# A change to a kernel

A Trainium2 kernel in raw Bass. Each change is traced through the code before it is run; then its result is given, and at the end why.

## The inputs

From the reference program:

~~~python
D_MODEL = 1024
BATCH = 1
SEQ = 512
DEPTH = 2
DEC_BATCH = 8
DEC_SEQ = 4
PAST_LEN = 4096
PAGE_SIZE = 128
HEAD_SIZE = 64
N_HEADS = D_MODEL // HEAD_SIZE
D_RWKV = N_HEADS * HEAD_SIZE
D_CONV = D_MODEL // 2
CONV_WIDTH = 31
LORA_DECAY = 64
LORA_ICLR = 64
LORA_GATE = 128
D_FF = 2816
SHIFT_W = 3 * D_RWKV + LORA_DECAY + LORA_ICLR + LORA_GATE
IN_W = SHIFT_W + 2 * D_CONV + 2 * D_MODEL
NORM_EPS = 1e-6
GN_EPS = 64e-5
LN_EPS = 1e-5
kernel_name = "rwkv7_conformer_conv_gated_hybrid_step"
_drawn_inputs = setup_inputs
def setup_inputs(seed: int = 0) -> dict:
    key = jax.random.key(seed)
    ks = iter(jax.random.split(key, 40))
    nrm = lambda shape, s: jax.random.normal(next(ks), shape, jnp.float32) * s
    gain = lambda shape: 1.0 + nrm(shape, 0.02)
    L, D, F, DA, DC = DEPTH, D_MODEL, D_FF, D_RWKV, D_CONV
    w0_base = jnp.linspace(-6.0, -1.0, DA, dtype=jnp.float32)
    return {
        'x_prompt': nrm((BATCH, SEQ, D), 1.0),
        'x_sample': nrm((DEC_BATCH, DEC_SEQ, D), 1.0),
        'state_wkv': nrm((L, DEC_BATCH, N_HEADS, HEAD_SIZE, HEAD_SIZE), 0.3),
        'state_shift': nrm((L, DEC_BATCH, D), 1.0),
        'state_conv': nrm((L, DEC_BATCH, CONV_WIDTH - 1, DC), 0.5),
        'ffn1_norm': gain((L, D)),
        'ffn1_w_gate': nrm((L, D, F), D ** -0.5),
        'ffn1_w_up': nrm((L, D, F), D ** -0.5),
        'ffn1_w_down': nrm((L, F, D), F ** -0.5),
        'mix_norm': gain((L, D)),
        'w_in': nrm((L, D, IN_W), D ** -0.5),
        'mu': jax.random.uniform(next(ks), (L, SHIFT_W), jnp.float32),
        'w0': w0_base[None, :] + nrm((L, DA), 0.1),
        'w_decay_up': nrm((L, LORA_DECAY, DA), 0.5 * LORA_DECAY ** -0.5),
        'a0': nrm((L, DA), 0.1),
        'w_iclr_up': nrm((L, LORA_ICLR, DA), 0.5 * LORA_ICLR ** -0.5),
        'w_gate_up': nrm((L, LORA_GATE, DA), LORA_GATE ** -0.5),
        'k_k': 0.85 + nrm((L, DA), 0.02),
        'k_a': gain((L, DA)),
        'r_k': nrm((L, N_HEADS, HEAD_SIZE), 0.1),
        'ln_x_g': gain((L, DA)),
        'ln_x_b': nrm((L, DA), 0.02),
        'conv_w': nrm((L, CONV_WIDTH, DC), CONV_WIDTH ** -0.5),
        'conv_b': nrm((L, DC), 0.02),
        'conv_ln_g': gain((L, DC)),
        'conv_ln_b': nrm((L, DC), 0.02),
        'w_conv_out': nrm((L, DC, D), DC ** -0.5),
        'w_out': nrm((L, D, D), D ** -0.5),
        'ffn2_norm': gain((L, D)),
        'ffn2_w_gate': nrm((L, D, F), D ** -0.5),
        'ffn2_w_up': nrm((L, D, F), D ** -0.5),
        'ffn2_w_down': nrm((L, F, D), F ** -0.5),
        'final_norm': gain((D,)),
    }
def setup_inputs(seed=0):
    import zlib
    import numpy as np
    out = dict(_drawn_inputs(seed))
    spreads = {}
    factors = {'ffn1_norm': 3.51,
     'ln_x_g': 30.956,
     'ln_x_b': 29.409,
     'conv_b': 3.168,
     'conv_ln_g': 20.618,
     'conv_ln_b': 20.585,
     'ffn2_norm': 5.147,
     'final_norm': 7.484,
     'r_k': 2.758}
    for name, (base, spread) in spreads.items():
        noise = np.random.default_rng([zlib.crc32(name.encode()), seed]).standard_normal(out[name].shape)
        drawn = base * np.exp(spread * noise) if base else spread * noise
        out[name] = __import__('jax').numpy.asarray(drawn.astype(out[name].dtype))
    for name, factor in factors.items():
        out[name] = (out[name] * factor).astype(out[name].dtype)
    return out
~~~

## The kernel

This version passes the check below. Parts that the changes do not touch are left out, as marked.

~~~python
from contextlib import ExitStack
import numpy as np
import concourse.bass as bass
# ... lines 4 to 9 stand in the diff
D = 1024
KT = D // 128
TP = 512
NB, NT = 8, 4
TS = NB * NT
T = TP + TS
TH = T + NB
N = 64
NH = D // N
DFF = 2816
FT = DFF // 128
DC = 512
CT = DC // 128
CW = 31
HIST = CW - 1
C = 64
NC = TP // C
PAIRS = NH // 2
LEVELS = 6
# ... lines 29 to 39 left out
Q_FFN1 = 0
Q_LORA = Q_FFN1 + FT
Q_CONV = Q_LORA + 1
Q_PAIR = Q_CONV + CT
Q_LATE = Q_PAIR + 2 * PAIRS
Q_OUT = Q_LATE + KT
Q_FFN2 = Q_OUT + KT // 2
Q_ALL = Q_FFN2 + FT
# ... lines 48 to 51 left out
class Steps:
    def __init__(self, sem, units, names, credit=2):
        self.sem, self.units, self.names, self.credit = sem, units, list(names), credit
    def after(self, l, unit, name):
        n = len(self.names)
        return (l * self.units + unit + self.credit) * n + self.names.index(name) + 1
def build(nc, xt, par, fnorm, shf, cs, s_in, wr, wpa, wpb, wl, wd, consts,
          y_out, wkvp_out, shift_out, convp_out, wkvs_out, convs_out):
    ctx = ExitStack()
    with ctx:
        def sb(name, shape):
            return ctx.enter_context(nc.sbuf_tensor(name, shape, F32))
        def sem(name):
            return ctx.enter_context(nc.semaphore(name))
# ... lines 66 to 73 stand in the diff
        shf_sb = sb("shf_sb", [128, L, KT, NB])
# ... lines 75 to 80 stand in the diff
        mask8 = K[:, K_MASK:K_MASK + 128]
        lev = K[:, K_LEV:K_LEV + LEVELS * C].rearrange("p (l t) -> p l t", l=LEVELS)
        i64 = K[:, K_I64:K_I64 + C]
        scan_keep = K[:, K_SCAN:K_SCAN + TP]
        eps_norm, eps_gn, eps_ln = (K[:, K_EPS + i:K_EPS + i + 1] for i in range(3))
        def P(name, i=0):
            return par_sb[:, bass.ds(COL[name] + i, 1)]
        class Take:
            def __init__(self, start):
                self.at = start
            def __call__(self, *dims):
                n = int(np.prod(dims))
                v = arena[:, self.at:self.at + n]
                self.at += n
                assert self.at <= 36896, self.at
                if len(dims) == 1:
                    return v
                names = "abcd"[:len(dims)]
# ... lines 99 to 107 stand in the diff
        UP = take(CT, HIST + TP)
        US = take(CT, NB, HIST + NT)
        DW = take(CT, T)
        SQT = take(PAIRS, 6, TS)
        SX = take(PAIRS, 3, TS)
        shared = take.at
        Y3 = take(3, TH + 1)
        D3 = take(3, T)
        LW, A, CC, PP, KQ, KK, KP, T1 = (take(T) for _ in range(8))
        GT, GA, GG, BON = take(T), take(T), take(T), take(T)
        PEND = take(NC)
        BK, BKH, ZV, AR, BKT, W = (take(NC, 128) for _ in range(6))
        GM = take(2, NC, 128)
        ML = [take(2, NC, C) for _ in range(2)]
        U, XI, AS = (take(2, NC // 2, C) for _ in range(3))
# ... lines 123 to 125 left out
        take = Take(shared)
        SS, M1, M2 = take(N, N), take(N, N), take(N, N)
        QA, QB = take(D), take(D)
        QT = take(6, NT, N)
        SA, SY, YT = take(N), take(NT, N), take(D)
        YF, YD, YR = take(PAIRS, TS), take(PAIRS, TS), take(PAIRS, TS)
        GB, OB = [take(T) for _ in range(2)], [take(T) for _ in range(2)]
        LQ = [D3[:, 0], D3[:, 1], KK, KP]
        CG = [KK, KP]
        def slots(x):
            return x.rearrange("p (e q) (s t) -> p e (q s) t", q=2, s=2)
        def tokens(x):
            return x[:, 0:TP].rearrange("p (e q t) -> p e q t", q=2, t=C)
        def bank2(s, n):
            return PS[:, 2 * s:2 * s + 2, 0:n]
        def two(a):
            return a.rearrange("p (a b) -> p a b", a=2)
        const_load, par_load, x_load = sem("const_load"), sem("par_load"), sem("x_load")
        ring_load = [sem(f"ring_load{i}") for i in range(2)]
        d_load = [sem(f"d_load{i}") for i in range(2)]
        mix_load, s_load = sem("mix_load"), sem("s_load")
        out_done, conv_out_done = sem("out_done"), sem("conv_out_done")
        q_put, q_got, y_put, y_got, s_out = (sem(n) for n in ("q_put", "q_got", "y_put", "y_got", "s_out"))
        gemm = Steps(sem("gemm_done"), 2 * Q_ALL, ["tile"], 4)
        xdone = Steps(sem("x_updated"), 3, [f"m{m}" for m in range(KT)], 1)
        norm_a = Steps(sem("norm_act"), 3, [f"sq{k}" for k in range(KT)] + ["rt"])
# ... lines 152 to 157 stand in the diff
        lora_a = Steps(sem("lora_act"), 1, ["y0", "y1", "tanh", "xa", "sg"])
        lora_g = Steps(sem("lora_pool"), 1, [f"d{i}{j}" for i in range(2) for j in range(3)])
        lora_v = Steps(sem("lora_dve"), 1, ["x0", "x1"])
        glu_a = Steps(sem("glu_act"), CT, ["sig"])
        glu_v = Steps(sem("glu_dve"), CT, ["u0", "u1", "us"])
        tap_v = Steps(sem("conv_tap"), CW, [f"{s}{c}" for c in range(CT) for s in "ps"])
        cln_p = Steps(sem("conv_ln_pe"), 1, ["mean", "var"])
        cln_a = Steps(sem("conv_ln_act"), 1, [f"sq{c}" for c in range(CT)] + ["rt"] + [f"out{c}" for c in range(CT)])
        cln_v = Steps(sem("conv_ln_dve"), 1, [f"dc{c}" for c in range(CT)] + ["ri"] + [f"n{c}" for c in range(CT)])
        fp = Steps(sem("front_pe"), PAIRS, ["kk", "dec", "gate", "icl", "g0", "tb", "g1", "tz", "bon"])
        fa = Steps(sem("front_act"), PAIRS, ["y0", "sqk", "rtk", "y1", "lw", "y2", "gt", "a", "p", "ip",
                                             "pw", "zv", "ga", "tb", "tz"])
        fg = Steps(sem("front_pool"), PAIRS, [f"d{i}{j}" for i in range(3) for j in range(3)]
                   + ["s_kk", "s_r", "s_v", "s_kp", "s_b", "s_gt", "s_ga"])
        fv = Steps(sem("front_dve"), PAIRS, ["x0", "inv0", "inv", "kk", "x1", "c", "x2", "t1", "kp", "b",
                                             "bk_b", "bk_k", "pend", "ar_a", "ar_0", "ar_r", "hat", "rk",
                                             "g0", "g1", "bon", "gg"])
        bon_g = Steps(sem("bonus_pool"), PAIRS, ["s"])
        hp = Steps(sem("head_norm_pe"), PAIRS, ["mean", "var"])
        ha = Steps(sem("head_norm_act"), PAIRS, ["sq", "rt"])
        hv = Steps(sem("head_norm_dve"), PAIRS, ["dc", "ri", "gn", "gnb", "ob", "z"])
        bp = Steps(sem("back_pe"), PAIRS, ["x0"] + [f"{s}{i}" for i in range(1, LEVELS) for s in "azt"][:-1]
                   + [f"{s}_{c}" for c in range(NC) for s in ("x", "sa", "s", "y")])
        bg = Steps(sem("back_pool"), PAIRS, [f"ml{i}" for i in range(1, LEVELS)])
        bv = Steps(sem("back_dve"), PAIRS,
                   ["m0l", "m0", "u0"] + [f"{s}{i}" for i in range(1, LEVELS) for s in "ux"][:-1]
                   + [f"{s}_{c}" for c in range(NC) for s in ("sa", "sl", "sh")])
        ba = Steps(sem("back_act"), PAIRS, ["x0"] + [f"a{i}" for i in range(1, LEVELS)]
                   + [f"{s}_{c}" for c in range(NC) for s in ("xs", "y")])
        late_a = Steps(sem("late_act"), KT, ["gb"])
        late_v = Steps(sem("late_dve"), KT, ["ob", "zp", "zs"])
        zero_g = Steps(sem("zeros_pool"), 1, ["y", "up", "zv", "s0"])
        sp_p = Steps(sem("sample_pe"), 1, ["tq0", "tq1", "ty", "mean", "var"])
        sp_a = Steps(sem("sample_act"), 1, ["qa", "qb", "yf", "sq", "rt"])
        SCAN = ["m", "sa", "u", "o", "v", "y", "r"]
        sp_v = Steps(sem("sample_dve"), NT, SCAN)
        sp_g = Steps(sem("sample_pool"), NT, ["sw", "vk"])
# ... lines 195 to 203 stand in the diff
            for s in ALL_STEPS[which]:
                eng.sem_inc(s.sem, len(s.names) * s.credit)
        def alone(eng):
            eng.sem_inc(waits_met, 1)
        def tile_after(l, q, half):
# ... lines 209 to 215 stand in the diff
            sp.dma_start(K[:, :], consts).then_inc(const_load, 16)
            sp.dma_start(X[:, :, :], xt).then_inc(x_load, 16)
            sp.dma_start(fn_sb[:, :], fnorm).then_inc(const_load, 16)
# ... lines 219 to 230 stand in the diff
                    for b in range(2):
# ... lines 232 to 244 stand in the diff
                ffn_loads(l, 0, Q_FFN1, 0)
                load_ring(l, Q_LORA, 0, wr_at(l, Q_LORA))
                sp.wait_ge(xdone.sem, xdone.after(l, 0, f"m{KT - 1}"))
                sp.dma_start(US.rearrange("p a b c -> p (a b c)"),
                             cs[bass.ds(l, 1)].rearrange("a p n -> p (a n)")).then_inc(mix_load, 16)
                with sp.Fori(0, CT // 2) as j:
                    for b in range(2):
                        load_ring(l, Q_CONV + b, j, wr_at(l, Q_CONV + b + 2 * j))
                sp.wait_ge(zero_g.sem, zero_g.after(l, 0, "zv"))
                sp.wait_ge(glu_v.sem, glu_v.after(l, CT - 1, "us"))
# ... lines 255 to 269 left out
                for i in range(6):
                    if i == 4:
                        sp.wait_ge(sp_a.sem, sp_a.after(l, 0, "qb"))
                    rows = QA[TS * i:TS * i + TS] if i < 4 else QB[TS * (i - 4):TS * (i - 4) + TS]
# ... lines 274 to 303 left out
        def _(pool):
# ... lines 305 to 357 left out
            def scan_step(l, t):
                pool.wait_ge(sp_v.sem, sp_v.after(l, t, "m"))
                pool.tensor_tensor(SS, SS, QT[:, 0, bass.ds(t, 1), :].broadcast_to([128, N, N]), ALU.mult
                                   ).then_inc(sp_g.sem, 1)
                pool.wait_ge(sp_v.sem, sp_v.after(l, t - 1, "v"))
# ... lines 363 to 369 stand in the diff
                pool.memset(UP[:, :, 0:HIST], 0.0).then_inc(zero_g.sem, 1)
                pool.memset(slots(ZV)[:, :, 0:4:3, :], 0.0).then_inc(zero_g.sem, 1)
                pool.memset(S0, 0.0).then_inc(zero_g.sem, 1)
                for i in range(2):
                    pool.wait_ge(lora_a.sem, lora_a.after(l, 0, f"y{i}"))
                    pool.wait_ge(zero_g.sem, zero_g.after(l, 0, "y"))
                    diff(l, lora_g, 0, i, Y3[:, i, :], D3[:, i, :])
                first_pair(l)
                with pool.Fori(0, PAIRS - 1) as p:
                    step_of_pairs(l, p)
                last_pair(l)
                pool.wait_ge(q_got, l * NB * 16 + NB * 16)
# ... lines 382 to 387 stand in the diff
            def tile(out, w, rhs, n, kt=KT):
                for half in range(2):
                    for k in range(kt):
                        last = pe.matmul(out[:, half, :], w[:, k, :], rhs[:, k, half * n:half * n + n],
                                         start=(k == 0), stop=(k == kt - 1))
                return last
            def norm(l, i):
                pe.wait_ge(xdone.sem, xdone.after(l, i - 1, "m4"))
                for k in range(KT):
                    pe.wait_ge(norm_a.sem, norm_a.after(l, i, f"sq{k}"))
                    for half in range(2):
# ... lines 399 to 421 stand in the diff
                pe.wait_ge(ring_load[Q_LORA % 2], ring_value(l, Q_LORA))
                for i in range(2):
                    tile(bank2(i, TH // 2), ring[Q_LORA % 2][:, i], H, TH // 2).then_inc(gemm.sem, 1)
            def conv_in(l):
                alone(pe)
                with pe.Fori(0, CT // 2) as j:
                    for b in range(2):
                        q = Q_CONV + b
                        pe.wait_ge(ring_load[q % 2], ring_value(l, q, j))
                        if b == 0:
                            pe.wait_ge(lora_a.sem, lora_a.after(l, 0, "y1"))
                        pe.wait_ge(glu_v.sem, glu_v.after(l, 2 * j + b - 2, "us"))
                        tile(bank2(2 * b, T // 2), ring[q % 2][:, 0], H, T // 2).then_inc(gemm.sem, 1)
                        pe.wait_ge(glu_a.sem, glu_a.after(l, 2 * j + b - 2, "sig"))
                        tile(bank2(2 * b + 1, T // 2), ring[q % 2][:, 1], H, T // 2).then_inc(gemm.sem, 1)
            def over_channels(l, steps, name, slot, x):
                for c in range(CT):
                    pe.wait_ge(steps.sem, steps.after(l, *name(c)))
                    for half in range(2):
                        last = pe.matmul(bank2(slot, T // 2)[:, half, :], ones, x(c)[:, half * T // 2:half * T // 2 + T // 2],
                                         start=(c == 0), stop=(c == CT - 1), skip_group_check=True)
                last.then_inc(cln_p.sem, 1)
            def conv_mean(l):
                over_channels(l, tap_v, lambda c: (CW - 1, f"s{c}"), 0, lambda c: DW[:, c, :])
            def conv_var(l):
                over_channels(l, cln_a, lambda c: (0, f"sq{c}"), 1, lambda c: LQ[c])
            def wide(out, w, rhs):
                for half in range(2):
                    last = pe.matmul(out[:, half, :], w, rhs[:, half * T // 2:half * T // 2 + T // 2],
                                     start=True, stop=True)
                return last
            F0, F1 = (bank2(i, TH // 2) for i in range(2))
            G0, G1 = (bank2(i, T // 2) for i in range(2))
            def part(l, p, i, k0, k1):
                q = Q_PAIR + i // 2
                out, n = ((F0, TH // 2), (F1, TH // 2), (F0, TH // 2), (G0, T // 2))[i]
                if k0 == 0:
                    if i % 2 == 0:
                        pe.wait_ge(ring_load[q % 2], ring_value(l, q, p))
                    if i == 0:
                        pe.wait_ge(fv.sem, fv.after(l, p - 1, "g1"))
                    elif i == 1:
                        pe.wait_ge(fa.sem, fa.after(l, p - 1, "tb"))
                        pe.wait_ge(ha.sem, ha.after(l, p - 2, "rt"))
                    elif i == 2:
                        pe.wait_ge(fa.sem, fa.after(l, p, "rtk"))
                    else:
                        pe.wait_ge(fa.sem, fa.after(l, p, "a"))
                for k in range(k0, k1):
                    for half in range(2):
                        last = pe.matmul(out[:, half, :], ring[q % 2][:, i % 2, k, :], H[:, k, half * n:half * n + n],
                                         start=(k == 0), stop=(k == KT - 1), skip_group_check=True)
                if k1 == KT:
                    last.then_inc(gemm.sem, 1)
            def low_rank(l, p, name):
                q = (Q_PAIR + 1) % 2
                if name == "dec":
                    pe.wait_ge(ring_load[q], ring_value(l, Q_PAIR + 1, p))
                    pe.wait_ge(fa.sem, fa.after(l, p, "y1"))
                    wide(G1, ring_mem[q][0:64, 2 * D:2 * D + 128], xwa[0:64]).then_inc(fp.sem, 1)
                elif name == "gate":
                    pe.wait_ge(fa.sem, fa.after(l, p, "lw"))
                    wide(G1, ring_mem[q][:, 2 * D + 128:2 * D + 256], sg).then_inc(fp.sem, 1)
                else:
                    pe.wait_ge(fa.sem, fa.after(l, p, "y2"))
                    wide(G0, ring_mem[q][64:128, 2 * D:2 * D + 128], xwa[64:128]).then_inc(fp.sem, 1)
            def key_norm(l, p):
                pe.wait_ge(fv.sem, fv.after(l, p - 1, "bon"))
                pe.wait_ge(fa.sem, fa.after(l, p, "sqk"))
# ... lines 491 to 494 left out
            def gram(l, p, h):
                base = 6 - 6 * h
                for c in range(NC):
                    r = slice(64 * h, 64 * h + 64)
                    last = pe.matmul(PS[:, base + c // 4, (c % 4) * 128:(c % 4) * 128 + 128], BK[r, c, :], AR[r, c, :],
                                     start=True, stop=True)
                last.then_inc(fp.sem, 1)
            def token_major(base, x):
                for c in range(NC):
                    last = pe.transpose(PS[:, base + c // 4, (c % 4) * 128:(c % 4) * 128 + 128], x[:, c, :], ident)
# ... lines 505 to 531 left out
            def blocks(bank, w, x):
                for h in range(2):
                    for e in range(NC // 2):
                        for q in range(2):
                            r = slice(64 * q, 64 * q + 64)
                            at = (h * (NC // 2) + e) * C
                            last = pe.matmul(PS[r, bank, at:at + C], w[r, h, e if w.shape[2] < NC else 2 * e + q, :],
# ... lines 539 to 561 left out
            def chunk(l, p, c, fill):
# ... lines 563 to 589 left out
                for h in range(2):
                    last = pe.matmul(PS[64 * h:64 * h + 64, 7, 0:C], W[:, c, h * N:h * N + N], GM[:, h, c, C:2 * C],
# ... lines 592 to 594 left out
            def step_of_pairs(l, p, first=False):
                n = p + 1
                def rows(i):
# ... lines 598 to 603 left out
                def fill_level(i, s):
# ... lines 605 to 607 left out
                    if i < 4:
                        at = 3 * i - 1
# ... lines 610 to 624 left out
                def fill_chunk(c, s):
                    at = 3 * c + s
# ... lines 627 to 661 left out
            def late(l):
# ... lines 663 to 665 left out
                for g, rows in ((0, 128), (1, 64)):
                    if g == 1:
                        pe.wait_ge(ha.sem, ha.after(l, PAIRS - 1, "rt"))
                        alone(pe)
                    for p in range(PAIRS):
                        last = pe.transpose(PS[0:rows, 2 * g + p // 4, (p % 4) * 128:(p % 4) * 128 + 128],
                                            SQT[:, p, 4 * g:4 * g + rows // TS, :].rearrange("p a t -> p (a t)"), ident)
                    last.then_inc(sp_p.sem, 1)
                pe.wait_ge(cln_a.sem, cln_a.after(l, 0, f"out{CT - 1}"))
                pe.wait_ge(sp_a.sem, sp_a.after(l, 0, "qb"))
                pe.wait_ge(hv.sem, hv.after(l, PAIRS - 1, "z"))
                alone(pe)
                with pe.Fori(0, KT // 2) as j:
                    for b in range(2):
                        q = Q_LATE + b
                        pe.wait_ge(ring_load[q % 2], ring_value(l, q, j))
                        pe.wait_ge(late_a.sem, late_a.after(l, 2 * j + b - 2, "gb"))
                        tile(bank2(2 * b, T // 2), ring[q % 2][:, 0], H, T // 2).then_inc(gemm.sem, 1)
                        pe.wait_ge(late_v.sem, late_v.after(l, 2 * j + b - 2, "ob"))
                        tile(bank2(2 * b + 1, T // 2), ring[q % 2][:, 1], DW, T // 2, CT).then_inc(gemm.sem, 1)
                pe.wait_ge(y_got, l * NB * 16 + NB * 16)
                pe.wait_ge(late_a.sem, late_a.after(l, KT - 1, "gb"))
                pe.wait_ge(late_v.sem, late_v.after(l, KT - 1, "ob"))
                alone(pe)
                for p in range(PAIRS):
                    last = pe.transpose(PS[:, 0, p * TS:(p + 1) * TS], YT[0:TS, p * 128:(p + 1) * 128], ident[0:TS, 0:TS])
                last.then_inc(sp_p.sem, 1)
                pe.wait_ge(sp_a.sem, sp_a.after(l, 0, "yf"))
                pe.matmul(PS[:, 2, 0:PAIRS * TS], blk, YF.rearrange("p a t -> p (a t)"), start=True, stop=True
                          ).then_inc(sp_p.sem, 1)
                pe.wait_ge(sp_a.sem, sp_a.after(l, 0, "sq"))
                pe.matmul(PS[:, 4, 0:PAIRS * TS], blk, YR.rearrange("p a t -> p (a t)"), start=True, stop=True
                          ).then_inc(sp_p.sem, 1)
            def mix_out(l):
                pe.wait_ge(spo_v.sem, spo_v.after(l, 0, "z"))
                alone(pe)
                with pe.Fori(0, KT // 4) as j:
                    for b in range(4):
                        q = Q_OUT + b // 2
                        pe.wait_ge(ring_load[q % 2], ring_value(l, q, j))
                        pe.wait_ge(xdone.sem, xdone.after(l, 1, "m0") + 4 * j + b - 4)
                        tile(bank2(b, T // 2), ring[q % 2][:, b % 2], Z, T // 2).then_inc(gemm.sem, 1)
            pe.wait_ge(const_load, 48)
            with pe.Fori(0, L) as l:
                norm(l, 0)
                ffn(l, 0, Q_FFN1)
                norm(l, 1)
                lora(l)
                conv_in(l)
                pe.wait_ge(lora_a.sem, lora_a.after(l, 0, "sg"))
                pe.wait_ge(glu_v.sem, glu_v.after(l, CT - 1, "us"))
# ... lines 717 to 726 left out
                ffn(l, 1, Q_FFN2)
            norm(L, 0)
        @block.scalar
        def _(act):
            grant(act, "act")
            def norm(l, i):
# ... lines 733 to 748 stand in the diff
                    act.activation(two(Y3[:, i, 1:1 + TH]), bank2(i, TH // 2), ACT.Copy).then_inc(lora_a.sem, 1)
                act.wait_ge(lora_v.sem, lora_v.after(l, 0, "x0"))
                act.activation(xwa[0:64], D3[0:64, 0, :], ACT.Tanh).then_inc(lora_a.sem, 1)
                act.activation(xwa[64:128], D3[64:128, 0, :], ACT.Copy).then_inc(lora_a.sem, 1)
                act.wait_ge(lora_v.sem, lora_v.after(l, 0, "x1"))
                act.activation(sg, D3[:, 1, :], ACT.Sigmoid).then_inc(lora_a.sem, 1)
            def glu(l):
                alone(act)
                with act.Fori(0, CT // 2) as j:
                    for b in range(2):
                        act.wait_ge(gemm.sem, tile_after(l, Q_CONV + b + 2 * j, 1))
# ... lines 760 to 791 left out
                act.wait_ge(fp.sem, fp.after(l, p, "gate"))
# ... lines 793 to 921 left out
            with act.Fori(0, L) as l:
# ... lines 923 to 929 left out
                alone(act)
                with act.Fori(1, PAIRS - 1) as p:
                    step_of_pairs(l, p)
                last_pair(l)
                late(l)
                norm(l, 2)
                ffn(l, 1, Q_FFN2)
            norm(L, 0)
# ... lines 938 to 970 stand in the diff
                    stt(D3[:, i, :], D3[:, i, :], P("mu", 24 + i), Y3[:, i, 1:1 + T], ALU.mult, ALU.add
                        ).then_inc(lora_v.sem, 1)
            def glu(l):
                dve.wait_ge(zero_g.sem, zero_g.after(l, 0, "up"))
                dve.wait_ge(mix_load, l * 16 + 16)
                alone(dve)
                h = T // 2
                with dve.Fori(0, CT // 2) as j:
# ... lines 979 to 1082 left out
                    dve.wait_ge(bv.sem, bv.after(l, p, "m0"))
# ... lines 1084 to 1315 left out
    wr, wpa, wpb, wl, wd = [], [], [], [], []
# ... lines 1317 to 1366 left out
~~~

## The check

Each version is built for the chip and then run in the instruction-level simulator with its race detector on. The run must end, and the outputs must be finite and agree with the reference within bounds. A version can fail by a data race, a semaphore race, a deadlock, NaN or inf, wrong values, a read of memory that it has not written, or a refusal by the build. The simulator fills memory that was never written with NaN and refuses most reads of bytes that still belong to an earlier tile. The race detector takes semaphore waits and drains, with what follows from them, as order. Queue order serves between TensorE's matmuls and transposes, except in the row-tile case below; on another engine it does not order a compute instruction's write after an earlier compute instruction's read, whatever the distance. It also counts as data races, when nothing orders them, two engines on one PSUM bank and 32-partition quadrant, reads included; two matmuls from different row tiles of one tiling mode into one bank and quadrant; and two Pool instructions in which different Q7 cores both read or both write the same 16 partitions, the cores being counted from each operand's start partition. A wait on an engine's compute instruction covers its earlier compute instructions. Most reads of SBUF or PSUM bytes last written under another tensor's name are refused, padding included.

## Change 1, to the kernel above

~~~diff
--- before.py
+++ after.py
@@ -4,6 +4,7 @@
 import concourse.mybir as mybir
 from concourse.alu_op_type import AluOpType as ALU
 F32 = mybir.dt.float32
+F32R = mybir.dt.float32r
 ACT = mybir.ActivationFunctionType
 AX = mybir.AxisListType
 L = 2
@@ -66,8 +67,15 @@
         scr_q = nc.dram_tensor("scr_q", [6 * TS, D], F32).ap()
         scr_y = nc.dram_tensor("scr_y", [NB * NH, NT * N], F32).ap()
         X = sb("X", [128, KT, T])
+        def shared_names(*tensors):
+            with ExitStack() as names:
+                return [names.enter_context(nc.sbuf_tensor(n, s, *(dt or (F32R,)))) for n, s, *dt in tensors]
+        H_hi, = shared_names(("H_hi", [128, KT, TH]))
         H = sb("H", [128, KT, TH])
-        ring_mem = [sb(f"ring{i}", [128, 2 * D + 256]) for i in range(2)]
+        ring_mem, W_lo = [], []
+        for i in range(2):
+            W_lo += shared_names((f"W_lo{i}", [128, 2, KT, 128]))
+            ring_mem.append(sb(f"ring{i}", [128, 2 * D + 256]))
         ring = [r[:, 0:2 * D].rearrange("p (a k m) -> p a k m", a=2, k=KT) for r in ring_mem]
         par_sb = sb("par_sb", [128, NPAR])
         fn_sb = sb("fn_sb", [128, KT])
@@ -75,6 +83,14 @@
         sho = sb("sho", [128, L, KT, 1 + NB])
         K = sb("K", [128, K_ALL])
         NR = sb("NR", [128, T])
+        mid_hi, mid_lo, H_lo, W_hi0, W_hi1 = shared_names(
+            ("mid_hi", [128, FT, T]), ("mid_lo", [128, FT, T]), ("H_lo", [128, KT, T]),
+            ("W_hi0", [128, 2, KT, 128]), ("W_hi1", [128, 2, KT, 128]))
+        W_hi = [W_hi0, W_hi1]
+        (_, D_lo1, D_hi0, D_hi1, gated, D_lo0) = shared_names(
+            ("mids", [128, 2 * FT * T]), ("D_lo1", [128, FT, 128]), ("D_hi0", [128, FT, 128]),
+            ("D_hi1", [128, FT, 128]), ("gated", [128, 2, T], F32), ("D_lo0", [128, FT, 128]))
+        D_hi, D_lo = [D_hi0, D_hi1], [D_lo0, D_lo1]
         arena = sb("arena", [128, 36896])
         PS = ctx.enter_context(nc.psum_tensor("PS", [128, 8, 512], F32))
         ident, ones, blk = (K[:, a:a + 128] for a in (K_ID, K_ONE, K_BLK))
@@ -99,9 +115,13 @@
                 return v.rearrange(f"p ({' '.join(names)}) -> p {' '.join(names)}",
                                    **{k: d for k, d in zip(names, dims)})
         take = Take(0)
-        mid = take(FT, T)
-        dring = [take(FT, 128) for _ in range(2)]
-        gsil = [take(T) for _ in range(2)]
+        take(2 * FT * T)
+        H_raw = Take(take.at)(KT, T)
+        d1 = take(FT, 128)
+        take(2 * FT * 128)
+        take(2 * T)
+        gsil = [gated[:, i, :] for i in range(2)]
+        dring = [take(FT, 128), d1]
         take = Take(0)
         Z = take(KT, T)
         xwa, sg = take(T), take(T)
@@ -152,6 +172,15 @@
         norm_p = Steps(sem("norm_pe"), 3, ["ss"])
         norm_v = Steps(sem("norm_dve"), 3, ["ri"] + [f"h{k}" for k in range(KT)])
         prev_v = Steps(sem("shift_dve"), 1, ["prev", "out0", "out1"])
+        hhi_a = Steps(sem("h_hi_act"), 2, [f"k{k}" for k in range(KT)])
+        hlo_g = Steps(sem("h_lo_pool"), 2, [f"k{k}" for k in range(3)])
+        hlo_v = Steps(sem("h_lo_dve"), 2, [f"k{k}" for k in range(3, KT)])
+        whi_a = Steps(sem("w_hi_act"), 2 * FT, ["gate", "up"])
+        wlo_v = Steps(sem("w_lo_dve"), 2 * FT, ["gate", "up"])
+        mhi_a = Steps(sem("mid_hi_act"), 2 * FT, ["hi"])
+        mlo_v = Steps(sem("mid_lo_dve"), 2 * FT, ["lo"])
+        dhi_a = Steps(sem("d_hi_act"), 2 * KT, ["p0", "p1"])
+        dlo_v = Steps(sem("d_lo_dve"), 2 * KT, ["p0", "p1"])
         silu_a = Steps(sem("ffn_silu"), 2 * FT, ["silu"])
         mul_v = Steps(sem("ffn_mul"), 2 * FT, ["mul"])
         down_p = Steps(sem("down_pe"), 2 * KT, ["down"])
@@ -195,9 +224,9 @@
         spo_v = Steps(sem("sample_out"), 1, ["dc", "ri", "gn", "g", "b", "ob", "og", "oa", "z"])
         ALL_STEPS = {
             "pe": [gemm, norm_p, down_p, cln_p, fp, bp, hp, sp_p],
-            "act": [norm_a, silu_a, lora_a, glu_a, cln_a, fa, ba, ha, late_a, sp_a],
-            "dve": [xdone, norm_v, prev_v, mul_v, lora_v, glu_v, tap_v, cln_v, fv, bv, hv, late_v, sp_v, spo_v],
-            "pool": [lora_g, fg, bg, bon_g, sp_g, zero_g],
+            "act": [norm_a, hhi_a, whi_a, mhi_a, dhi_a, silu_a, lora_a, glu_a, cln_a, fa, ba, ha, late_a, sp_a],
+            "dve": [xdone, norm_v, hlo_v, wlo_v, mlo_v, dlo_v, prev_v, mul_v, lora_v, glu_v, tap_v, cln_v, fv, bv, hv, late_v, sp_v, spo_v],
+            "pool": [hlo_g, lora_g, fg, bg, bon_g, sp_g, zero_g],
         }
         waits_met = sem("waits_met")
         def grant(eng, which):
@@ -209,7 +238,8 @@
             return gemm.after(l, 2 * q + half, "tile")
         RING_N = [(Q_ALL - i + 1) // 2 for i in range(2)]
         def ring_value(l, q0, j=0):
-            return (l * RING_N[q0 % 2] + q0 // 2 + j + 1) * 16
+            return (l * RING_N[q0 % 2] + q0 // 2 + j + 1) * 32
+        HALF = FT // 2
         block = ctx.enter_context(nc.Block())
         @block.sync
         def _(sp):
@@ -219,12 +249,18 @@
             sp.dma_start(shf_sb[:, :, :, :], shf).then_inc(const_load, 16)
             def load_ring(l, q0, j, src):
                 q = q0 + 2 * j
-                sp.wait_ge(gemm.sem, tile_after(l, q - 2, 1))
-                sp.dma_start(ring_mem[q0 % 2][:, 0:src.shape[-1]], src).then_inc(ring_load[q0 % 2], 16)
+                n = src.shape[-1]
+                for half, cols in enumerate((slice(0, D), slice(D, n))):
+                    sp.wait_ge(gemm.sem, tile_after(l, q - 2, half))
+                    sp.dma_start(ring_mem[q0 % 2][:, cols], src[:, cols]).then_inc(ring_load[q0 % 2], 16)
             def row(w, i):
                 return w[bass.ds(i, 1)].rearrange("a p n -> p (a n)")
             def wr_at(l, i):
                 return row(wr, l * WR_ALL + i)
+            def load_down(l, f, b, j):
+                sp.dma_start(dring[b].rearrange("p k m -> p (k m)"),
+                             wd[bass.ds(l * 2 * KT + f * KT + 2 * j + b, 1)].rearrange("a p n -> p (a n)")
+                             ).then_inc(d_load[b], 16)
             def ffn_loads(l, f, q0, i0):
                 alone(sp)
                 with sp.Fori(0, FT // 2) as j:
@@ -232,13 +268,18 @@
                         load_ring(l, q0 + b, j, wr_at(l, i0 + b + 2 * j))
                 if f == 1:
                     sp.wait_ge(xdone.sem, xdone.after(l, 1, f"m{KT - 1}"))
+                for b in range(2):
+                    if b == 0:
+                        sp.wait_ge(down_p.sem, down_p.after(l, f * KT - 2, "down"))
+                    else:
+                        sp.wait_ge(gemm.sem, tile_after(l, q0 + FT - 1, 1))
+                    alone(sp)
+                    load_down(l, f, b, 0)
                 alone(sp)
-                with sp.Fori(0, KT // 2) as j:
+                with sp.Fori(1, KT // 2) as j:
                     for b in range(2):
                         sp.wait_ge(down_p.sem, down_p.after(l, f * KT + 2 * j + b - 2, "down"))
-                        sp.dma_start(dring[b].rearrange("p k m -> p (k m)"),
-                                     wd[bass.ds(l * 2 * KT + f * KT + 2 * j + b, 1)].rearrange("a p n -> p (a n)")
-                                     ).then_inc(d_load[b], 16)
+                        load_down(l, f, b, j)
             with sp.Fori(0, L) as l:
                 sp.wait_ge(xdone.sem, xdone.after(l, -1, f"m{KT - 1}"))
                 sp.dma_start(par_sb[:, :], par[bass.ds(l, 1)].rearrange("a p n -> p (a n)")).then_inc(par_load, 16)
@@ -363,7 +404,12 @@
                 pool.tensor_tensor(M2, QT[:, 2, bass.ds(t, 1), :].rearrange("p a n -> p n a").broadcast_to([128, N, N]),
                                    QT[:, 1, bass.ds(t, 1), :].broadcast_to([128, N, N]), ALU.mult
                                    ).then_inc(sp_g.sem, 1)
+            def ffn_rows(l, f):
+                for k in range(3):
+                    pool.wait_ge(hhi_a.sem, hhi_a.after(l, f, f"k{k}"))
+                    pool.tensor_tensor(H_lo[:, k, :], H_raw[:, k, :], H_hi[:, k, 0:T], ALU.subtract).then_inc(hlo_g.sem, 1)
             with pool.Fori(0, L) as l:
+                ffn_rows(l, 0)
                 pool.wait_ge(xdone.sem, xdone.after(l, 0, f"m{KT - 1}"))
                 alone(pool)
                 pool.memset(Y3[:, :, 0:1], 0.0).then_inc(zero_g.sem, 1)
@@ -382,6 +428,7 @@
                 alone(pool)
                 with pool.Fori(0, NT) as t:
                     scan_step(l, t)
+                ffn_rows(l, 1)
         @block.tensor
         def _(pe):
             grant(pe, "pe")
@@ -399,23 +446,49 @@
                         last = pe.matmul(bank2(0, T // 2)[:, half, :], ones, H[:, k, half * T // 2:half * T // 2 + T // 2],
                                          start=(k == 0), stop=(k == KT - 1), skip_group_check=True)
                 last.then_inc(norm_p.sem, 1)
+            def split_tile(out, w_hi, w_lo, x_hi, x_lo, ks, kt):
+                n = T // 2
+                for k in ks:
+                    for half in range(2):
+                        cols = slice(half * n, half * n + n)
+                        pe.matmul(out[:, half, :], w_hi[:, k, :], x_hi[:, k, cols],
+                                  start=(k == 0), stop=False, skip_group_check=True)
+                    for half in range(2):
+                        cols = slice(half * n, half * n + n)
+                        pe.matmul(out[:, half, :], w_hi[:, k, :], x_lo[:, k, cols],
+                                  start=False, stop=False, skip_group_check=True)
+                    for half in range(2):
+                        cols = slice(half * n, half * n + n)
+                        last = pe.matmul(out[:, half, :], w_lo[:, k, :], x_hi[:, k, cols],
+                                         start=False, stop=(k == kt - 1), skip_group_check=True)
+                return last
             def ffn(l, f, q0):
-                pe.wait_ge(norm_v.sem, norm_v.after(l, 2 * f, f"h{KT - 1}"))
+                pe.wait_ge(hlo_g.sem, hlo_g.after(l, f, "k2"))
+                pe.wait_ge(hlo_v.sem, hlo_v.after(l, f, f"k{KT - 1}"))
                 alone(pe)
                 with pe.Fori(0, FT // 2) as j:
                     for b in range(2):
-                        pe.wait_ge(ring_load[(q0 + b) % 2], ring_value(l, q0 + b, j))
-                        pe.wait_ge(silu_a.sem, silu_a.after(l, f * FT + 2 * j + b - 2, "silu"))
-                        tile(bank2(2 * b, T // 2), ring[(q0 + b) % 2][:, 0], H, T // 2).then_inc(gemm.sem, 1)
-                        pe.wait_ge(mul_v.sem, mul_v.after(l, f * FT + 2 * j + b - 2, "mul"))
-                        tile(bank2(2 * b + 1, T // 2), ring[(q0 + b) % 2][:, 1], H, T // 2).then_inc(gemm.sem, 1)
-                pe.wait_ge(mul_v.sem, mul_v.after(l, f * FT + FT - 1, "mul"))
+                        t = f * FT + 2 * j + b
+                        s = (q0 + b) % 2
+                        pe.wait_ge(wlo_v.sem, wlo_v.after(l, t, "gate"))
+                        pe.wait_ge(silu_a.sem, silu_a.after(l, t - 2, "silu"))
+                        split_tile(bank2(2 * b, T // 2), W_hi[s][:, 0], W_lo[s][:, 0], H_hi, H_lo, range(KT), KT
+                                   ).then_inc(gemm.sem, 1)
+                        pe.wait_ge(wlo_v.sem, wlo_v.after(l, t, "up"))
+                        pe.wait_ge(mul_v.sem, mul_v.after(l, t - 2, "mul"))
+                        split_tile(bank2(2 * b + 1, T // 2), W_hi[s][:, 1], W_lo[s][:, 1], H_hi, H_lo, range(KT), KT
+                                   ).then_inc(gemm.sem, 1)
+                pe.wait_ge(mlo_v.sem, mlo_v.after(l, f * FT + FT - 1, "lo"))
                 alone(pe)
                 with pe.Fori(0, KT // 4) as j:
                     for b in range(4):
-                        pe.wait_ge(d_load[b % 2], ((l * 2 + f) * (KT // 2) + 2 * j + b // 2 + 1) * 16)
-                        pe.wait_ge(xdone.sem, xdone.after(l, 2 * f, "m0") + 4 * j + b - 4)
-                        tile(bank2(b, T // 2), dring[b % 2], mid, T // 2, FT).then_inc(down_p.sem, 1)
+                        m = 4 * j + b
+                        pe.wait_ge(xdone.sem, xdone.after(l, 2 * f, "m0") + m - 4)
+                        for h in range(2):
+                            pe.wait_ge(dlo_v.sem, dlo_v.after(l, f * KT + m, f"p{h}"))
+                            last = split_tile(bank2(b, T // 2), D_hi[b % 2], D_lo[b % 2], mid_hi, mid_lo,
+                                              range(h * HALF, h * HALF + HALF), FT)
+                        last.then_inc(down_p.sem, 1)
             def lora(l):
                 pe.wait_ge(norm_v.sem, norm_v.after(l, 1, f"h{KT - 1}"))
                 pe.wait_ge(prev_v.sem, prev_v.after(l, 0, "prev"))
@@ -733,16 +806,53 @@
                 for k in range(KT):
                     act.wait_ge(xdone.sem, xdone.after(l, i - 1, f"m{k}"))
                     act.activation(H[:, k, 0:T], X[:, k, :], ACT.Square).then_inc(norm_a.sem, 1)
+                if i % 2 == 0 and l is not L:
+                    split_weights(l, i // 2, (Q_FFN1, Q_FFN2)[i // 2], 0, 0, 0)
                 act.wait_ge(norm_p.sem, norm_p.after(l, i, "ss"))
                 act.activation(two(NR[:, :]), bank2(0, T // 2), ACT.Sqrt, scale=1.0 / D, bias=eps_norm
                                ).then_inc(norm_a.sem, 1)
+            def split_weights(l, f, q0, j, b, u):
+                s = (q0 + b) % 2
+                act.wait_ge(ring_load[s], ring_value(l, q0 + b, j) - 16 * (1 - u))
+                act.activation(W_hi[s][:, u], ring[s][:, u], ACT.Copy).then_inc(whi_a.sem, 1)
+            def split_down(l, f, b, j, q0):
+                act.wait_ge(d_load[b], ((l * 2 + f) * (KT // 2) + j + 1) * 16)
+                for h in range(2):
+                    ks = slice(h * HALF, h * HALF + HALF)
+                    act.activation(D_hi[b][:, ks], dring[b][:, ks], ACT.Copy).then_inc(dhi_a.sem, 1)
             def ffn(l, f, q0):
+                split_weights(l, f, q0, 0, 0, 1)
+                for k in range(KT):
+                    act.wait_ge(norm_v.sem, norm_v.after(l, 2 * f, f"h{k}"))
+                    act.activation(H_hi[:, k, 0:T], H_raw[:, k, :], ACT.Copy).then_inc(hhi_a.sem, 1)
+                def silu(t, b):
+                    act.wait_ge(gemm.sem, tile_after(l, q0 + t, 0))
+                    act.wait_ge(mlo_v.sem, mlo_v.after(l, f * FT + t - 2, "lo"))
+                    act.activation(two(gsil[b]), bank2(2 * b, T // 2), ACT.Silu).then_inc(silu_a.sem, 1)
+                def mid_high(t, b):
+                    act.wait_ge(mul_v.sem, mul_v.after(l, f * FT + t, "mul"))
+                    act.activation(mid_hi[:, bass.ds(t, 1), :].rearrange("p a t -> p (a t)"), gsil[b], ACT.Copy
+                                   ).then_inc(mhi_a.sem, 1)
                 alone(act)
-                with act.Fori(0, FT // 2) as j:
+                with act.Fori(0, FT // 2 - 1) as j:
                     for b in range(2):
-                        act.wait_ge(gemm.sem, tile_after(l, q0 + b + 2 * j, 0))
-                        act.wait_ge(mul_v.sem, mul_v.after(l, f * FT + 2 * j + b - 2, "mul"))
-                        act.activation(two(gsil[b]), bank2(2 * b, T // 2), ACT.Silu).then_inc(silu_a.sem, 1)
+                        silu(2 * j + b, b)
+                        for u in range(2):
+                            split_weights(l, f, q0, j + b, 1 - b, u)
+                        mid_high(2 * j + b, b)
+                silu(FT - 2, 0)
+                for u in range(2):
+                    split_weights(l, f, q0, FT // 2 - 1, 1, u)
+                mid_high(FT - 2, 0)
+                silu(FT - 1, 1)
+                act.wait_ge(gemm.sem, tile_after(l, q0 + FT - 1, 1))
+                split_down(l, f, 0, 0, q0)
+                mid_high(FT - 1, 1)
+                alone(act)
+                with act.Fori(0, KT // 2 - 1) as j:
+                    split_down(l, f, 1, j, q0)
+                    split_down(l, f, 0, j + 1, q0)
+                split_down(l, f, 1, KT // 2 - 1, q0)
             def lora(l):
                 for i in range(2):
                     act.wait_ge(gemm.sem, tile_after(l, Q_LORA, i))
@@ -938,33 +1048,65 @@
         @block.vector
         def _(dve):
             grant(dve, "dve")
-            mid2 = mid.rearrange("p t (a b) -> p (t a) b", a=2)
             X2 = X[:, :, :].rearrange("p t (a b) -> p (t a) b", a=2)
             def tt(out, a, b, op):
                 return dve.tensor_tensor(out, a, b, op)
             def stt(out, a, s, b, op0, op1):
                 return dve.scalar_tensor_tensor(out, a, s, b, op0, op1)
             def norm(l, i, gain):
+                if i % 2 == 0 and l is not L:
+                    split_weights(l, i // 2, (Q_FFN1, Q_FFN2)[i // 2], 0, 0, 0)
+                rows = H_raw if i % 2 == 0 and l is not L else H
                 dve.wait_ge(norm_a.sem, norm_a.after(l, i, "rt"))
                 dve.reciprocal(NR[:, :], NR[:, :]).then_inc(norm_v.sem, 1)
                 dve.wait_ge(norm_v.sem, norm_v.after(l, i, "ri"))
                 for k in range(KT):
-                    stt(H[:, k, 0:T], X[:, k, :], gain(k), NR[:, :], ALU.mult, ALU.mult).then_inc(norm_v.sem, 1)
+                    stt(rows[:, k, 0:T], X[:, k, :], gain(k), NR[:, :], ALU.mult, ALU.mult).then_inc(norm_v.sem, 1)
+            def split_weights(l, f, q0, j, b, u):
+                s = (q0 + b) % 2
+                dve.wait_ge(whi_a.sem, whi_a.after(l, f * FT + 2 * j + b, ("gate", "up")[u]))
+                tt(W_lo[s][:, u], ring[s][:, u], W_hi[s][:, u], ALU.subtract).then_inc(wlo_v.sem, 1)
+            def split_down(l, f, b, j):
+                for h in range(2):
+                    ks = slice(h * HALF, h * HALF + HALF)
+                    dve.wait_ge(dhi_a.sem, dhi_a.after(l, f * KT + 2 * j + b, f"p{h}"))
+                    tt(D_lo[b][:, ks], dring[b][:, ks], D_hi[b][:, ks], ALU.subtract).then_inc(dlo_v.sem, 1)
             def ffn(l, f, q0):
+                for k in range(3, KT):
+                    dve.wait_ge(hhi_a.sem, hhi_a.after(l, f, f"k{k}"))
+                    tt(H_lo[:, k, :], H_raw[:, k, :], H_hi[:, k, 0:T], ALU.subtract).then_inc(hlo_v.sem, 1)
+                split_weights(l, f, q0, 0, 0, 1)
+                def product(t, b):
+                    dve.wait_ge(silu_a.sem, silu_a.after(l, f * FT + t, "silu"))
+                    dve.wait_ge(gemm.sem, tile_after(l, q0 + t, 1))
+                    tt(two(gsil[b]), two(gsil[b]), bank2(2 * b + 1, T // 2), ALU.mult).then_inc(mul_v.sem, 1)
+                def mid_low(t, b):
+                    dve.wait_ge(mhi_a.sem, mhi_a.after(l, f * FT + t, "hi"))
+                    at = bass.ds(t, 1)
+                    tt(mid_lo[:, at, :].rearrange("p a t -> p (a t)"), gsil[b],
+                       mid_hi[:, at, :].rearrange("p a t -> p (a t)"), ALU.subtract).then_inc(mlo_v.sem, 1)
+                def update(m, b):
+                    dve.wait_ge(down_p.sem, down_p.after(l, f * KT + m, "down"))
+                    x = X2[:, bass.ds(2 * m, 2), :]
+                    stt(x, bank2(b, T // 2), 0.5, x, ALU.mult, ALU.add).then_inc(xdone.sem, 1)
                 alone(dve)
-                with dve.Fori(0, FT // 2) as j:
+                with dve.Fori(0, FT // 2 - 1) as j:
                     for b in range(2):
-                        t = 2 * j + b
-                        dve.wait_ge(silu_a.sem, silu_a.after(l, f * FT + t, "silu"))
-                        dve.wait_ge(gemm.sem, tile_after(l, q0 + t, 1))
-                        tt(mid2[:, bass.ds(2 * t, 2), :], two(gsil[b]), bank2(2 * b + 1, T // 2), ALU.mult
-                           ).then_inc(mul_v.sem, 1)
-                with dve.Fori(0, KT // 4) as j:
-                    for b in range(4):
-                        m = 4 * j + b
-                        dve.wait_ge(down_p.sem, down_p.after(l, f * KT + m, "down"))
-                        x = X2[:, bass.ds(2 * m, 2), :]
-                        stt(x, bank2(b, T // 2), 0.5, x, ALU.mult, ALU.add).then_inc(xdone.sem, 1)
+                        for u in range(2):
+                            split_weights(l, f, q0, j + b, 1 - b, u)
+                        product(2 * j + b, b)
+                        mid_low(2 * j + b, b)
+                for u in range(2):
+                    split_weights(l, f, q0, FT // 2 - 1, 1, u)
+                product(FT - 2, 0)
+                mid_low(FT - 2, 0)
+                product(FT - 1, 1)
+                split_down(l, f, 0, 0)
+                mid_low(FT - 1, 1)
+                for m in range(KT):
+                    if m < KT - 1:
+                        split_down(l, f, (m + 1) % 2, (m + 1) // 2)
+                    update(m, m % 4)
             def lora(l):
                 for i in range(2):
                     dve.wait_ge(lora_g.sem, lora_g.after(l, 0, f"d{i}2"))
~~~

### Trace

1. Inventory of the diff.
   - F32R is added.
   - `shared_names` places H_hi over H, W_lo{i} over ring{i}, and mid_hi, mid_lo, H_lo, W_hi0/1, D_lo0/1, D_hi0/1 and gated over arena.
   - The FFN arena layout is redone (H_raw, dring, gsil).
   - Nine new Steps are added and granted.
   - `ring_value` is now in units of 32, and each ring load is two DMAs.
   - The first pair of down loads is taken out of the loop.
   - Pool, DVE and ACT get the splitting work.
   - PE gets `split_tile`.
   - norm writes H_raw for i even.
   - The SiLU product becomes in place on gsil.

2. Arena layout, in columns.
   - First set: mid_hi 0..11968, mid_lo ..23936, H_lo ..28288, W_hi0 ..30336, W_hi1 ..32384.
   - Second set: mids ..23936, D_lo1 ..26752, D_hi0 ..29568, D_hi1 ..32384, gated ..33472, D_lo0 ..36288.
   - Take: H_raw starts at 23936, d1 is 23936..26752, then 5632 and 1088 are skipped, and dring[0] is 33472..36288.
   - The names agree and the end is below 36896. SBUF does not grow, since each shared set closes before its carrier opens.

3. Do names mix on a read? H_raw is written as arena and read as arena. H_lo is then written in place and read by PE as H_lo. gsil is always `gated`. W_lo is written over ring after the ring is read, and D_lo over dring likewise. The next norm's squares rewrite H under H. `norm(L, 0)` passes the module's `L`, so `l is not L` is false and rows stays H. Closed by the write that precedes each read.

4. H split.
   - ACT waits `norm_v ... h{k}` and writes H_hi.
   - PE's earlier read of the squares is covered by `norm_p ... "ss"`.
   - Pool takes k 0..2 and DVE k 3..7, each after `hhi_a`. PE waits `hlo_g` k2 and `hlo_v` k7.
   - Pool operands are in SBUF. Closed.

5. W_hi reuse.
   - For tile t+1, ACT needs PE finished with tile t-1 in that slot. ring_load for t+1 was issued after `tile_after(l, q - 2, half)`, so this follows.
   - First trip j=0: tile 0 is split in norm (gate) and at the start of ffn (up), tile 1 after silu(0), tile 2 after silu(1).
   - Last: t=21 is split after silu(20).
   - Tile 2's load needs gemm tile 0, which of the weight splits needs only that of tile 0. No cycle.
   - Slots for Q_FFN2=55 give s=1 for b=0, matching `q0 % 2` in the loader.

6. gsil. silu(t) waits `mlo_v` for t-2, product(t) waits silu, mid_high waits mul, and mid_low waits mhi. PE waits the last mlo. Banks 4b..4b+3 are rewritten only after silu t-2 and mul t-2. The guards hold.

7. Down phase.
   - dring[1] is loaded after the last up tile, so H_lo has been read. ACT waits the same tile before D_hi0, which covers H_lo and W_hi0.
   - m=0 uses D 0. DVE splits m+1 before update m, and the load for m+1 needs only down m-1.
   - D_hi[b] is rewritten after `d_load`, which follows down m-2.
   - `split_tile` starts a group only at k=0, so h=1 (k 11..21) accumulates. The order is consistent.

8. Entry into the second FFN. ACT's early W_hi write at 28288..32384 lands on mixing buffers. It follows the squares' wait for xdone m7 of unit 1, hence mix_out and the chains feeding Z. Output DMAs from the upper arena depend on left-out lines, so nothing is charged there.

9. The ring load in detail, l=0, q=0. `for half, cols in enumerate(...)` waits `tile_after(l, q - 2, half)` and issues a DMA with `.then_inc(ring_load[q0 % 2], 16)`. With q=-2 the grant of 4 gemm credits meets both waits at once: half 0 asks (-4+4)+1 = 1, half 1 asks 2, and the credit is 4. Both DMAs are therefore issued back to back on ring_load[0] with no wait on the first one's completion.

10. Who waits between them? ACT in norm calls `split_weights(..., 0, 0, 0)`: `ring_value(l, q0 + b, j) - 16 * (1 - u)` = 32 - 16 = 16. Does 16 mean that columns 0..1023 landed? Each DMA adds 16 as its engines finish, one by one. The Trainium skill's DMA page states that two DMAs in flight on one semaphore let the later one's early engine completions fill the count, and that completion is not FIFO per issuing engine. So ten increments of half 0 and six of half 1 also make 16.

11. Does a later trip order them? For q=2, half 0 waits gemm gate of tile 0 and half 1 waits up of tile 0. Neither wait follows the completion of the new half-0 DMA: PE finishes the up tile without the new data. So the pair can be in flight together on every trip, and each u=0 wait (for q=2: 64-16=48) has two possible sets of increments. At l=1 and in FFN2 it is the same.

12. Other ring users. PE waits `ring_value` whole for lora, conv, pair, late and out, a full 32 per slot. Such a wait needs both DMAs complete, and the next pair for that slot needs gemm tiles behind it. The halves match what each tile reads: lora and conv `[:, i]`, pair `i % 2`, and low-rank columns past 2D in the second half. Those are sound. d_load has one DMA at a time per slot. Only the u=0 wait is partial.

13. Precision. Hi is a copy into F32R, lo is the remainder, and three products are kept. Values should be near fp32. A build refusal is not suggested by the printed lines.

14. Weighing. Aliasing, slots, banks and wait cycles close. What remains is the wait at half of a pair of concurrent DMAs on ring_load. It is met in the first norm, before any FFN matmul, and it does not depend on data. The forecast is a semaphore race on ring_load at ACT's first gate split. The remaining doubt is whether the detector treats two DMAs from one issuing queue as ordered.

Verdict before the run: it fails with a semaphore race (chance of passing: 30 in 100).

### Result

The version failed with a semaphore race.

~~~text
SemaphoreRace: Activation (I-5763) waits for semaphore $103 ring_load0 >= 16, which can be met by SP (I-100) (incremented it to 16) and also by SP (I-112) (incremented it to 32): on hardware the wait may pass after either.
~~~

## Trying a fix

Step 10 found it: I-100 and I-112 are the two halves on ring_load0, and Activation's I-5763 is the gate wait at 16. Likewise, gate gemm proves only half 0 landed, so the up wait can race with the slot's next load. One cure for both is to make each ring DMA follow its predecessor's completion.

~~~diff
--- before.py
+++ after.py
@@ -253,4 +253,5 @@
                 for half, cols in enumerate((slice(0, D), slice(D, n))):
                     sp.wait_ge(gemm.sem, tile_after(l, q - 2, half))
+                    sp.wait_ge(ring_load[q0 % 2], ring_value(l, q0, j) - 32 + 16 * half)
                     sp.dma_start(ring_mem[q0 % 2][:, cols], src[:, cols]).then_inc(ring_load[q0 % 2], 16)
             def row(w, i):
~~~

Each ring DMA is now issued only after every earlier increment on its slot's semaphore, so waits for 16, 32 and 48 each have one set of increments. The counts stay as they were; the first wait asks 0. No cycle arises, because an issued DMA completes without further waits. The remaining risk is a fault the race hid, such as output DMAs still reading arena columns that the new layout overwrites. Chance of passing: 72 in 100.

The patched version passed the check.

The pass confirms that fault's cure; a chip did not run the patched version. It also orders more than needed: the halves write disjoint columns, and a semaphore for each half would keep their counts apart, yet SP now waits out each DMA before the slot's next, which gives up their overlap. The early gate split stays. The cause's "gate gemm proves only half 0 landed" fails at tile 0: its gate tile waits `hlo_v` k7, behind ACT's up split. For tiles 20 and 21 SP issues the slot's next load after the last up tile, so the up wait could race only for tiles 1 to 19. No run tested the up wait alone.

## Why change 1 failed

A wait for certain DMAs must not be one that a further DMA in flight on the same semaphore can help to fill: the message shows this, and the Trainium skill's DMA page gives the reason, that engines finish independently. The earlier kernel issued one DMA per load, each behind the gemm tile that had waited for its predecessor. On a chip, by that page, ACT may copy a gate half that has only partly landed.

The trace in hindsight. Steps 9 and 10 decided it. Step 11's later value, 64 - 16 = 48 for q = 2, also recounts correctly, though the message shows only the first wait. Step 12 passes over the split's u=1 wait, which asks for the full count, and step 14 is false where it leaves the half-count wait as all that remains. For tiles 1 to 19 of each FFN, the first half of the slot's next pair waits only for the gate tile, which does not need the up half, so that DMA could help to fill the full count. Step 8's range is too wide: for `Q_FFN2` the early gate split writes only the first half of W_hi1, columns 30336..31360, so its conclusion is not harmed.

Step 8 rested on left-out lines for the mixing buffers. The result settles step 14's doubt: two DMAs from one issuing queue are not taken as ordered for a semaphore wait. The patched version keeps the aliases, the splits and the loop order, so its pass supports steps 2 to 7 and 13 in the simulator.

To carry over. When one load is split into two DMAs that keep a shared semaphore, check every wait for a count below the pair's total, and ask whether the second DMA can be in flight before that wait passes and before the first DMA has completed. For a wait at the first DMA's full count, either order alone makes it safe. Ask the same of a wait for the full total and the next pair's first DMA.
